# A change to a kernel

A Trainium2 kernel in raw Bass. Each change is traced through the code before it is run; then its result is given, and at the end why.

## The inputs

From the reference program:

~~~python
D_MODEL = 1024
BATCH = 1
SEQ = 1024
DEPTH = 1
DEC_BATCH = 8
DEC_SEQ = 1
PAST_LEN = 1024
PAGE_SIZE = 128
DIL_GROUPS = ((128, 1), (512, 4), (2048, 16))
N_GROUPS = len(DIL_GROUPS)
HEADS_PER_GROUP = 4
ATT_HEADS = N_GROUPS * HEADS_PER_GROUP
ATT_HEAD_DIM = 64
ATT_WIDTH = ATT_HEADS * ATT_HEAD_DIM
ATT_OUT_WIDTH = HEADS_PER_GROUP * ATT_HEAD_DIM
ALIBI_EXP = 8.0
DN_HEADS = 4
DN_HEAD_DIM = 128
DN_WIDTH = DN_HEADS * DN_HEAD_DIM
DN_CONV = 4
DN_CHUNK = 64
DT_MIN = 1e-3
DT_MAX = 1e-1
D_FF = 2816
FFN_CONV = 3
DEEPNORM_ALPHA = (2 * DEPTH) ** 0.25
DEEPNORM_BETA = (8 * DEPTH) ** -0.25
LN_EPS = 1e-5
RMS_EPS = 1e-6
OFF_DN_QKV = 3 * ATT_WIDTH
OFF_DN_Z = OFF_DN_QKV + 3 * DN_WIDTH
OFF_DN_BETA = OFF_DN_Z + DN_WIDTH
OFF_DN_A = OFF_DN_BETA + DN_HEADS
OFF_GATE = OFF_DN_A + DN_HEADS
IN_WIDTH = OFF_GATE + 2 * D_MODEL
kernel_name = 'hybrid_dilated_attn_gated_deltanet_convffn_deepnorm_step'
~~~

The reference program's inputs, by name, type and shape:

~~~text
x_prompt: float32 [1, 1024, 1024]
x_sample: float32 [8, 1, 1024]
cache_kv_w128: float32 [1, 8, 128, 2, 4, 64]
cache_kv_w512: float32 [1, 8, 512, 2, 4, 64]
cache_kv_w2048: float32 [1, 8, 1024, 2, 4, 64]
state_dn_conv: float32 [1, 8, 3, 1536]
state_dn_S: float32 [1, 8, 4, 128, 128]
state_ffn_conv: float32 [1, 8, 2, 2816]
w_in: float32 [1, 1024, 6408]
w_dn_conv: float32 [1, 4, 1536]
dn_a_log: float32 [1, 4]
dn_dt_bias: float32 [1, 4]
dn_onorm_w: float32 [1, 128]
w_att_out: float32 [1, 256, 1024]
w_dn_out: float32 [1, 512, 1024]
w_o: float32 [1, 1024, 1024]
ln1_g: float32 [1, 1024]
ln1_b: float32 [1, 1024]
w_up: float32 [1, 1024, 5632]
w_ffn_conv: float32 [1, 3, 2816]
b_ffn_conv: float32 [1, 2816]
w_down: float32 [1, 2816, 1024]
ln2_g: float32 [1, 1024]
ln2_b: float32 [1, 1024]
~~~

## The kernel

This version passes the check below. Parts that the changes do not touch are left out, as marked.

~~~python
import numpy as np
import concourse.bass as bass
from concourse import mybir
from contextlib import ExitStack
F32 = mybir.dt.float32
F32R = mybir.dt.float32r
ALU = mybir.AluOpType
ACT = mybir.ActivationFunctionType
AX = mybir.AxisListType
P = 128
D_MODEL, SEQ, SAMPLES = 1024, 1024, 8
D_FF = 2816
# ... lines 13 to 15 left out
DN_H, DN_D = 4, 128
# ... lines 17 to 35 left out
TILES = SEQ // P
PAST = (128, 512, 1024)
SKEYS = (8, 8, 4)
SK = sum(SKEYS)
# ... lines 40 to 59 left out
HB = P // 2
QB = HB // 2
D_TRI, D_NEG, D_ONE, D_LEV, D_IDQ, D_END = np.cumsum([0, P, P, P, 5 * QB, QB]).tolist()
def third(j):
    return slice(j * TW, (j + 1) * TW)
def build(nc, I, O):
    ctx = ExitStack()
    with ctx:
        def sem(name):
            return ctx.enter_context(nc.semaphore(name))
        def held(stack, name, shape, dt=F32):
            return stack.enter_context(nc.sbuf_tensor(name, shape, dt))
        att_scr = nc.dram_tensor("att_scr", [GROUPS, SEQ, HPG * 66], F32).ap()
        dn_scr = nc.dram_tensor("dn_scr", [16, P, TOK], F32).ap()
        g_scr = nc.dram_tensor("g_scr", [TILES, DN_H * P], F32).ap()
# ... lines 75 to 82 left out
        ident = cst[:, C_ID:C_ID + P]
# ... lines 84 to 110 left out
        with middle:
            oh = held(middle, "oh", [P, 6, TOK], F32R)
            ol = held(middle, "ol", [P, 6, TOK], F32R)
            keys = qkv[:, 0:SK // 4, 0:SEQ].rearrange("p t (j e) -> p t j e", e=256)
            vals = qkv[:, 6:6 + SK // 4, 0:SEQ].rearrange("p t (j e) -> p t j e", e=256)
# ... lines 116 to 120 left out
            with ExitStack() as zone:
# ... lines 122 to 124 left out
                ssc = held(zone, "ssc", [P, SK, 4])
                sbias = held(zone, "sbias", [P, SK, 4])
# ... lines 127 to 143 left out
            with part:
# ... lines 145 to 150 left out
                Xw, Loff, Yw = (held(part, n, [P, 4, HB]) for n in ("Xw", "Loff", "Yw"))
                LTq, XTq, Lo32, X, Y = (held(part, n, [P, 4, QB]) for n in ("LTq", "XTq", "Lo32", "X", "Y"))
                Lb = [held(part, f"Lb{n}", [P, 4, QB]) for n in range(2)]
                gT = held(part, "gT", [DN_H * TILES, P])
                qkt = held(part, "qkt", [P, 8, P])
                four = lambda ap: ap.rearrange("p (h k) -> p h k", h=4)
                XTf = four(XT[:])
# ... lines 158 to 186 left out
        B56 = ctx.enter_context(nc.psum_tensor("B56", [P, 2, 512], F32))
# ... lines 188 to 225 left out
        half_set = sem("half_set")
        values_in = sem("values_in")
        ss_ready, rs_ready = sem("ss_ready"), sem("rs_ready")
        cf_pe, cf_dve, cf_act = sem("cf_pe"), sem("cf_dve"), sem("cf_act")
        g_turned, g_stored, g_in = sem("g_turned"), sem("g_stored"), sem("g_in")
        decay_sum, decay_exp, decay_weighted = sem("decay_sum"), sem("decay_exp"), sem("decay_weighted")
        front_done = sem("front_done")
        squared, k_summed, k_rooted = sem("squared"), sem("k_summed"), sem("k_rooted")
        kd_ready, vp_ready, at_ready = sem("kd_ready"), sem("vp_ready"), sem("at_ready")
# ... lines 235 to 242 stand in the diff
        o_squared, o_summed, o_rooted, on_ready, on_done, of_ready, of_high, of_low = (
            sem("o_squared"), sem("o_summed"), sem("o_rooted"), sem("on_ready"), sem("on_done"), sem("of_ready"),
            sem("of_high"), sem("of_low"))
        ae_ready, ae_exp, ao_ready, ao_done, ao_high, ao_low = (
            sem("ae_ready"), sem("ae_exp"), sem("ao_ready"), sem("ao_done"), sem("ao_high"), sem("ao_low"))
# ... lines 248 to 254 stand in the diff
                for half in (0, 1):
                    yield i * 2 + (first + half), half, i
        def peeled(first, count):
            for n in range(first, first + count):
                yield n, n % 2, None
        def after(eng, s, n):
            if not (isinstance(n, int) and n <= 0):
                eng.wait_ge(s, n)
        def bulk(eng):
# ... lines 264 to 309 left out
        QUARTER = [slice(n * QB, (n + 1) * QB) for n in range(4)]
        def quarter_blocks(which=range(4)):
            for h in range(DN_H):
                for n in which:
                    yield h, n, QUARTER[n], slice(h * QB, (h + 1) * QB)
        QUARTERS = 18
        LEVELS = 6
        class Beside:
            def __init__(self, u, par, units, quarter, start_unit):
                self.u, self.par, self.units, self.quarter, self.start_unit, self.c = (
                    u, par, units, quarter, start_unit, 0)
            def run(self, n):
                end = min(self.c + n, QUARTERS * self.units)
                for c in range(self.c, end):
                    x, q = c // QUARTERS, c % QUARTERS
                    if q == 0:
                        self.start_unit(self.u + x, (self.par + x) % 2)
                    self.quarter(self.u + x, (self.par + x) % 2, q // 6, q % 6)
                self.c = end
            def rest(self):
                self.run(QUARTERS * self.units)
        def tiles():
            u = U_GATE + EARLY
# ... lines 333 to 339 stand in the diff
                    yield f, j, 2 * f + j
            for f in range(KT):
                yield f, 2, 2 * KT + f
        MIX_SLICE = 3 * U_MIX
        MIX_USED = 3 * (U_MIX - U_BRANCH)
        MIX_PAIRS = {17: ((0, 0), (0, 1)), 18: ((0, 2),), 19: ((0, 3),), 20: ((1, 0),), 21: ((1, 1),), 22: ((1, 2),)}
        MIX_AFFINE = {19: ((0, 0), (0, 1)), 20: ((0, 2), (0, 3)), 21: ((1, 0),), 22: ((1, 1),), 23: ((1, 2),)}
        def mix_weights(f):
            if f < 2:
                return wh[:, f, :], wl[:, f, :]
# ... lines 350 to 373 left out
        LN_BANKS = ((B34[:, 0, :], B34[:, 1, :]), (B56[:, 0, :], B56[:, 1, :]), (B34[:, 0, :], B34[:, 1, :]))
# ... lines 375 to 382 left out
        def _(sp):
# ... lines 384 to 406 left out
            def turned_out(f, par):
                sp.wait_ge(rows_turned, f + 1)
                for q in range(4):
                    dst = tok_scr[bass.ds(f, 1)].squeeze(0).rearrange("(n t) (q e) -> q t n e", t=QB, e=QB)[q]
                    sp.dma_start(dst, pre[QUARTER[q], par, 3:3 + SEQ].rearrange("t (n e) -> t n e", e=QB)).then_inc(
                        turned_stored[par], 16)
            def cached(n, dst, sems):
                g, t = ((0, 0), (0, 1), (2, 0), (1, 0), (1, 1))[n]
                a = dst is vals
                src = I[f"cache{g}"].rearrange("b (c j d) e -> (b c) j d e", c=16, d=DIL[g][1])
                sp.dma_start(dst[:, n], src[:, 4 * t:4 * t + 4, 0, 256 * a:256 * a + 256]).then_inc(sems, 16)
            for b, par, g, n, prev, kind in blocks_of(sp, next_bias):
                load(b + (U_BLK + 2), par)
                if isinstance(b, int) and b in (2 * BLOCKS + 4, 2 * BLOCKS + 5):
                    sp.wait_ge(kv_stored, 48)
                    for m in ((0, 1) if b == 2 * BLOCKS + 4 else (2, 3, 4)):
                        cached(m, keys, samp_in)
# ... lines 424 to 461 left out
                sp.dma_start(gate_scr[bass.ds(u - U_GATE, 1)].squeeze(0), gth[:, par, :]).then_inc(gate_stored[par], 16)
            def qk_rows(t):
                sp.dma_start(dqk[:, t % 2], dn_scr[0:8, :, t * P:(t + 1) * P].rearrange("f p t -> p f t")).then_inc(
                    dn_in, 16)
            def kq_turned(t):
                sp.dma_start(qkt[:], tok_scr[0:8, t * P:(t + 1) * P, :].rearrange("f t e -> t f e")).then_inc(kq_in, 16)
            def v_turned(t):
                sp.dma_start(dv[:], tok_scr[8:12, t * P:(t + 1) * P, :].rearrange("f t e -> t f e")).then_inc(v_in, 16)
            def decays(t):
# ... lines 471 to 485 stand in the diff
            gate_out(U_GATE + EARLY - 1, (EARLY - 1) % 2)
            for i, u, units in tiles():
                load(u + 2, u % 2)
                if i < TILES:
                    if i > 0:
                        sp.wait_ge(ao_low, i + 1)
                    sp.dma_start(abuf[:].rearrange("p g h c -> p g (h c)"),
                                 att_scr[:, i * P:(i + 1) * P, :].rearrange("g t c -> t g c")).then_inc(att_in, 16)
                if i > 0:
                    after(sp, of_ready, i - 1)
                    sp.dma_start(zin[:], dn_scr[12:16, :, (i - 1) * P:i * P].rearrange("f p t -> p f t")).then_inc(z_in, 16)
                if i + 1 < TILES:
                    sp.wait_ge(decay_weighted, i + 1)
                    decays(i + 1)
# ... lines 500 to 503 left out
                for x in range(1, units):
# ... lines 505 to 509 left out
                gate_out(u + units - 1, (u + units - 1) % 2)
# ... lines 511 to 576 left out
        def _(pool):
# ... lines 578 to 600 left out
            for i, u, units in tiles():
                if i < TILES:
                    norm_root(i)
                for x in range(units):
# ... lines 605 to 649 left out
        def _(pe):
            def products(dst, par, j, ks, x=None, first=True, last=True):
                hi, lo = x or (xh, xl)
                for n, (k, xk) in enumerate(ks):
                    w = slice(k * P, (k + 1) * P)
                    for m, (a, b) in enumerate(((wh, hi), (wl, hi), (wh, lo))):
                        col = b[:, j, xk, :] if hi is hh else b[:, xk, third(j)]
                        ins = nc.tensor.matmul(dst, a[:, par, w], col,
                                               start=first and n == 0 and m == 0,
                                               stop=last and n == len(ks) - 1 and m == 2)
                return ins
            def slice_start(u, par, j, n=KT):
                after(pe, taken, u * 3 + (j - 2))
                pe.wait_ge(w_lo, u + 1)
                return products(U[:, j, 0:TW], par, j, [(k, k) for k in range(n)], last=n == KT)
# ... lines 665 to 668 left out
            ba_bank = (B34[0:16, 0, 0:TW], B34[0:16, 1, 0:TW], B56[0:16, 0, 0:TW])
            for k in range(KT):
                w = slice(k * P, (k + 1) * P)
                first, last = k == 0, k == KT - 1
# ... lines 673 to 683 left out
                for j in range(THIRDS):
                    ins = nc.tensor.matmul(ba_bank[j], wbr[:, k, :], xl[:, k, third(j)], start=False, stop=last)
                if last:
                    ins.then_inc(ba_rows, 1)
                for j in range(THIRDS):
                    ins = nc.tensor.matmul(U[:, j, 0:TW], wh[:, 0, w], xl[:, k, third(j)], start=False, stop=last)
                    if last:
# ... lines 691 to 705 left out
            for b, par, g, n, prev, kind in blocks_of(pe):
# ... lines 707 to 722 left out
                for j in range(2):
                    ins = nc.tensor.transpose(B7[:, j * P:(j + 1) * P], v_st[:, j, :], ident)
# ... lines 725 to 729 left out
                for slot in range(HPG):
                    for part in range(parts):
                        c = ((slot % 2) * 2 + part) * P
                        ins = nc.tensor.transpose(B56[:, slot // 2, c:c + P], pb[:, slot, part, :], ident)
# ... lines 734 to 744 left out
            def start_unit(u, par):
                pe.wait_ge(w_lo, u + 1)
            def quarter(u, par, j, c):
# ... lines 748 to 756 left out
            beside = Beside(U_GATE, 0, EARLY, quarter, start_unit)
# ... lines 758 to 763 left out
            for n in range(18):
                dst = (B34, B56, B7)[n // 8]
                dst = dst[0:SAMPLES, n % 8 // 4, n % 4 * P:(n % 4 + 1) * P] if n < 16 else \
                    B7[0:SAMPLES, (n - 16) * P:(n - 15) * P]
                ins = nc.tensor.matmul(dst, qkv[:, n, SEQ:TOK], ident, start=True, stop=True)
            step(ins)
            beside.run(S_FILLS[0])
# ... lines 771 to 775 left out
            beside.run(S_FILLS[1])
# ... lines 777 to 781 left out
            nc.tensor.matmul(B56[0:DN_H * TILES, 0, 0:P], gall.rearrange("p t h -> p (t h)"), tri, start=True,
                             stop=True).then_inc(cf_pe, 1)
            beside.run(S_FILLS[2])
            pe.wait_ge(g_turned, 1)
            pe.wait_ge(samp_dve, 1)
            nc.tensor.matmul(B7[0:4, 0:P], sm[:, 0, :], ident, start=True, stop=True)
            ins = nc.tensor.matmul(B7[0:4, P:P + SAMPLES], sm[0:SAMPLES, 1, :], ident[0:SAMPLES, 0:SAMPLES],
# ... lines 789 to 791 left out
            step(nc.tensor.matmul(B34[0:SAMPLES, 0, 0:4], sm[0:4, 4:6, :].rearrange("p a c -> p (a c)"),
                                  ident[0:4, 0:4], start=True, stop=True))
            pe.wait_ge(samp_dve, 3)
            step(nc.tensor.matmul(B56[:, 0, 0:4], cst[0:SAMPLES, C_R:C_FOLD], sm[0:SAMPLES, 6, :],
                                  start=True, stop=True))
            beside.run(S_FILLS[3])
# ... lines 798 to 801 left out
            for n in range(3):
                nc.tensor.matmul(B7[0:SAMPLES, 0:256], ident[0:SAMPLES, 0:SAMPLES], self_p[:, n, :], start=False,
                                 stop=n == 2)
            nc.tensor.matmul(B7[0:SAMPLES, 256:260], rt[:], sm[:, 7, :], start=True, stop=False)
            for n in range(3):
                ins = nc.tensor.matmul(B7[0:SAMPLES, 256:260], ident[0:SAMPLES, 0:SAMPLES], self_s[:, n, :],
                                       start=False, stop=n == 2)
            step(ins)
            beside.run(S_FILLS[4])
            pe.wait_ge(samp_dve, 5)
            for n in range(2):
                ins = nc.tensor.matmul(B34[:, 1, n * SAMPLES:(n + 1) * SAMPLES], o8[:, n * P:(n + 1) * P],
                                       ident[0:SAMPLES, 0:SAMPLES], start=True, stop=True)
# ... lines 815 to 817 left out
            def turned(t):
                pe.wait_ge(on_ready, t + 1)
                for h, c in heads:
                    ins = nc.tensor.transpose(B7[:, c], of[:, h, :], ident)
# ... lines 822 to 834 left out
            def updates(t):
                pe.wait_ge(r_ready, t + 1)
                pe.wait_ge(xt_ready, (t + 1) * (LEVELS + 1))
# ... lines 838 to 850 left out
            for i, u, units in tiles():
                beside = Beside(u, u % 2, units, quarter, start_unit)
                f_turn, f_keys, f_mask, f_x, f_level, f_scan = FILLS[units]
                after(pe, xt_ready, i * (LEVELS + 1))
                if i > 1:
                    turned(i - 2)
                if i == TILES:
                    state_read(TILES - 1)
                    beside.run(5)
                    updates(TILES - 1)
                    beside.run(3)
                    outputs(TILES - 1)
                    beside.rest()
                    turned(TILES - 1)
                    break
                beside.run(f_keys)
                pe.wait_ge(dn_in, 16 * i + 16)
                after(pe, o_ready, i - 1)
                pe.wait_ge(ao_low, i + 1)
                for h, c in heads:
                    nc.tensor.matmul(B34[:, 0, c], dqk[:, i % 2, 4 + h, :], dqk[:, i % 2, 4 + h, :], start=True, stop=True)
                    ins = nc.tensor.matmul(B34[:, 1, c], dqk[:, i % 2, 4 + h, :], dqk[:, i % 2, h, :], start=True,
# ... lines 873 to 886 stand in the diff
                    if lv < LEVELS - 2:
                        for h, n, r, c in quarter_blocks():
                            ins = nc.tensor.matmul(B56[r, 1, c], Lb[(lv + 1) % 2][r, h, :], X[r, h, :], start=True,
                                                   stop=True)
                    elif lv == LEVELS - 2:
                        for h, n, r, c in quarter_blocks((0, 2)):
                            ins = nc.tensor.matmul(B56[QUARTER[n + 1], 1, c], Lo32[r, h, :], X[r, h, :], start=True,
                                                   stop=True)
                    else:
                        pe.wait_ge(xt_diag, i * 2 + 1)
                        for h in range(DN_H):
                            ins = nc.tensor.matmul(B56[HI, 1, h * HB:(h + 1) * HB], Loff[LO, h, :], Xw[LO, h, :],
                                                   start=True, stop=True)
                    ins.then_inc(y_done, 1)
                    if i > 0 and lv in (1, 3, 4):
                        if lv == 1:
                            beside.run(f_level[lv])
                        (state_read, updates, outputs)[lv // 2 if lv < 4 else 2](i - 1)
                    if lv == 5:
                        beside.run(f_level[lv])
                        pe.wait_ge(ao_ready, i + 1)
                        pe.wait_ge(s_ready, i + 1)
                        for n in range(2):
                            ins = nc.tensor.transpose(B34[:, 0, n * P:(n + 1) * P], ao[:].rearrange(
                                "p h e -> p (h e)")[:, n * P:(n + 1) * P], ident)
                        ins.then_inc(ao_done, 1)
                    if lv not in (1, 5) or i == 0 and lv == 1:
                        beside.run(f_level[lv] + (2 if i == 0 and lv in (1, 3, 4) else 0))
                    pe.wait_ge(y_taken, i * LEVELS + (lv + 1))
                    pe.wait_ge(xt_ready, i * (LEVELS + 1) + (lv + 1))
# ... lines 917 to 925 stand in the diff
                        for h, n, r, c in quarter_blocks((1,)):
                            ins = nc.tensor.matmul(B56[r, 0, c], XTq[r, h, :], Y[r, h, :], start=True, stop=True)
                        ins.then_inc(z_done, 1)
                        for h, n, r, c in quarter_blocks((1, 3)):
                            ins = nc.tensor.matmul(B7[QUARTER[n - 1], c], Y[r, h, :], XTq[r, h, :], start=True, stop=True)
                    else:
                        for h in range(DN_H):
                            ins = nc.tensor.matmul(B7[LO, h * HB:(h + 1) * HB], Yw[HI, h, :], XTf[HI, h, HB:P],
                                                   start=True, stop=True)
                    ins.then_inc(zt_done, 1)
                beside.rest()
            beside = Beside(U_BRANCH - BESIDE_SAMPLES, (U_BRANCH - BESIDE_SAMPLES) % 2, BESIDE_SAMPLES, quarter, start_unit)
            beside.run(12)
# ... lines 939 to 942 left out
            beside.run(3)
# ... lines 944 to 946 left out
            beside.run(3)
            pe.wait_ge(rs_ready, 1)
            nc.tensor.matmul(B34[:, 1, 64:128], s64[0:64, 1, 0:1].to_broadcast([64, P]), ident[0:64, 0:64], start=True,
                             stop=True).then_inc(ds_pe, 1)
            beside.run(5)
# ... lines 952 to 960 left out
            for n in range(8):
                h, b0 = n // 2, n % 2 * 4
                pe.wait_ge(ds_scaled, n + 1)
                bank = B56[:, n % 2, :]
# ... lines 965 to 973 left out
            beside.run(2)
            sample_out(7).then_inc(ds_o, 1)
            beside.run(2)
            pe.wait_ge(ds_act, 3)
            nc.tensor.matmul(B34[0:32, 1, 0:1], s64[:, 0, 0:32], one, start=True, stop=True).then_inc(ds_pe, 1)
            beside.run(3)
            pe.wait_ge(rs_ready, 2)
            nc.tensor.matmul(B34[:, 1, 64:96], s64[0:32, 1, 1:2].to_broadcast([32, P]), ident[0:32, 0:32], start=True,
                             stop=True).then_inc(ds_pe, 1)
            beside.rest()
            dbank = (B34[:, 0, :], B34[:, 1, :], B56[:, 0, :])
# ... lines 985 to 1011 left out
            def ln_spread(ln, j):
                pe.wait_ge(ln_root, ln * THIRDS + j + 1)
                for w in range(SPOTS):
                    ins = nc.tensor.matmul(spread[j][1][:, w * SPOT:(w + 1) * SPOT],
                                           lst[0:SPOT, j, 8 + w:9 + w].to_broadcast([SPOT, P]), ident[0:SPOT, 0:SPOT],
# ... lines 1017 to 1022 left out
            def last_later(u, n, before, last, count, read=None):
                pe.wait_ge(w_lo, u + 1)
                for j in range(THIRDS):
# ... lines 1026 to 1028 left out
                    products(U[:, j, 0:TW], 0, j, [(k, k) for k in range(n - 1)], (xh, xl), last=False)
                pe.wait_ge(last, count)
# ... lines 1031 to 1033 left out
            def mix_products(f, j, s, ks, first=True, last=True):
                a, b = mix_weights(f)
                for k in ks:
                    c = slice(k * P, (k + 1) * P)
                    for m, (w, x) in enumerate(((a, xh), (b, xh), (a, xl))):
                        ins = nc.tensor.matmul(U[:, s % 3, 0:TW], w[:, c], x[:, k, third(j)],
                                               start=first and k == ks[0] and m == 0, stop=last and k == ks[-1] and m == 2)
                return ins
            for f, j, s in mix_slices():
                pe.wait_ge(used, MIX_USED + s - 2)
                pe.wait_ge(w_lo, U_MIX + f + 1)
                if s < 2:
                    mix_products(f, j, s, range(KT - 1), last=False)
# ... lines 1047 to 1054 left out
                if beside:
                    mix_products(f, j, s, range(4), last=False)
# ... lines 1057 to 1061 left out
            def ffn_slice(dst, par, j, ks, first=True, last=True):
                ins = products(dst, par, j, all_k[ks], (hh, hl), first, last)
                if last:
                    ins.then_inc(slice_done, 1)
            def first_tile():
                pe.wait_ge(w_lo, U_FFN + 1)
                for j in range(THIRDS):
# ... lines 1069 to 1082 left out
                    ffn_slice(OPEN_B[j], 1, j, slice(0, 5), last=False)
# ... lines 1084 to 1132 left out
        def _(act):
# ... lines 1134 to 1137 left out
            def high(u, par):
                act.wait_ge(w_in[par], (u - par) * 8 + 16)
                after(act, slice_done, u * 3 - 3)
                nc.scalar.activation(wh[:, par, :], stage[:, par, :], ACT.Copy).then_inc(w_hi, 1)
            def take(u, j, dst):
                act.wait_ge(slice_done, u * 3 + (j + 1))
                nc.scalar.activation(dst, U[:, j, 0:TW], ACT.Copy).then_inc(taken, 1)
            high(0, 0)
            for i, (a, b) in enumerate(X_PIECES):
                act.wait_ge(x_in[i], 16)
                for k in range(a, b):
                    nc.scalar.activation(xh[:, k, :], xraw[:, k, :], ACT.Copy).then_inc(x_hi, 1)
                if i == 0:
                    act.wait_ge(wba_in, 16)
                    nc.scalar.activation(wbr[:, :, 0:8], wba[:], ACT.Copy).then_inc(wba_split, 1)
# ... lines 1153 to 1166 left out
            for b, par, g, n, prev, kind in blocks_of(act):
# ... lines 1168 to 1182 left out
                nc.scalar.activation(vtok[:, par, :], B7[:, 0:256], ACT.Copy).then_inc(v_taken, 1)
# ... lines 1184 to 1194 left out
                if parts == 2:
                    src, dst = B56[:, :, :], pts[:].rearrange("p (a c) k -> p a (c k)", a=2)
                else:
                    src = B56[:].rearrange("p a (c t k) -> p a c t k", t=2, k=P)[:, :, :, 0, :]
                    dst = pts[:].rearrange("p (a c t) k -> p a c t k", a=2, t=2)[:, :, :, 0, :]
                nc.scalar.activation(dst, src, ACT.Copy).then_inc(pt_taken, 1)
# ... lines 1201 to 1214 left out
            def start_unit(u, par):
                high(u + 1, 1 - par)
            def quarter(u, par, j, c):
# ... lines 1218 to 1222 left out
            beside = Beside(U_GATE, 0, EARLY, quarter, start_unit)
# ... lines 1224 to 1227 left out
            nc.scalar.activation(flat[:, 0:1024], B34[0:SAMPLES, :, :], ACT.Copy)
            nc.scalar.activation(flat[:, 1024:2048], B56[0:SAMPLES, :, :], ACT.Copy)
            nc.scalar.activation(flat[:, 2048:2304], B7[0:SAMPLES, 0:256], ACT.Copy).then_inc(samp_act, 1)
            act.wait_ge(samp_act, 1)
            nc.scalar.activation(sq[:, :, 0, :], sq[:, :, 0, :], ACT.Copy, scale=HD ** -0.5).then_inc(samp_act, 1)
            beside.run(S_FILLS[0])
            act.wait_ge(samp_pe, 2)
            nc.scalar.activation(qb[:, 0:2, :], B34[:, 0, :], ACT.Copy)
            nc.scalar.activation(qb[:, 2, :], B34[:, 1, 0:256], ACT.Copy).then_inc(samp_act, 1)
            beside.run(S_FILLS[1])
            act.wait_ge(cf_pe, 1)
            nc.scalar.activation(gT[:], B56[0:DN_H * TILES, 0, 0:P], ACT.Copy).then_inc(g_turned, 1)
# ... lines 1240 to 1243 left out
            nc.scalar.activation(onh[:], cst[:, C_ON:C_ON + 1], ACT.Copy, scale=0.5).then_inc(cf_act, 1)
            beside.run(S_FILLS[2])
# ... lines 1246 to 1248 left out
            nc.scalar.activation(ssc[:], ssc[:], ACT.Exp)
            nc.scalar.activation(self_s[:], self_s[:], ACT.Exp).then_inc(samp_act, 1)
            def decay_of(t):
                act.wait_ge(decay_sum, t + 1)
                for h in range(DN_H):
                    ins = nc.scalar.activation(ET[:, h, :], ET[:, h, :], ACT.Exp,
                                               bias=cf[:, 4, t * DN_H + h:t * DN_H + h + 1])
                ins.then_inc(decay_exp, 1)
            def squares(t):
# ... lines 1258 to 1266 stand in the diff
            nc.scalar.activation(oh[:, 0:2, SEQ:TOK], osp, ACT.Copy).then_inc(ao_high, 1)
            act.wait_ge(samp_dve, 5)
            squares(0)
            beside.rest()
            def decayed_out(t):
                act.wait_ge(ks_done, t + 1)
                after(act, of_low, t)
                for h in range(DN_H):
                    ins = nc.scalar.activation(of[:, h, :], B34[:, 1, h * P:(h + 1) * P], ACT.Identity, bias=0.0,
                                               scale=cf[:, 1, t * DN_H + h:t * DN_H + h + 1])
                ins.then_inc(qs_taken, 1)
            def update_of(t):
                act.wait_ge(u_done, t + 1)
                nc.scalar.activation(us[:], B34[:, 0, :], ACT.Copy, scale=-1.0).then_inc(u_taken, 1)
# ... lines 1281 to 1286 left out
            def value_sides(t):
                act.wait_ge(k_rooted, t + 1)
                act.wait_ge(v_in, 16 * t + 16)
                for h in range(DN_H):
                    ins = nc.scalar.activation(vp[:, t % 2, h, :], dv[:, h, :], ACT.Identity, bias=0.0,
                                               scale=rn[:, 2, h:h + 1])
                ins.then_inc(vp_ready, 1)
            def out_squares(t):
                act.wait_ge(o_ready, t + 1)
                nc.scalar.activation(sqq[:], of[:], ACT.Square).then_inc(o_squared, 1)
# ... lines 1297 to 1304 stand in the diff
                    decayed_out(TILES - 1)
                    beside.run(5)
                    update_of(TILES - 1)
                    beside.run(3)
                    out_squares(TILES - 1)
                    beside.rest()
                    out_high(TILES - 1)
                    break
                if i > 1:
# ... lines 1314 to 1321 stand in the diff
                    if lv < LEVELS - 1:
                        nc.scalar.activation(Y[:], four(B56[:, 1, 0:4 * QB]), ACT.Copy).then_inc(y_taken, 1)
                    else:
                        nc.scalar.activation(Yw[HI], four(B56[HI, 1, 0:4 * HB]), ACT.Copy).then_inc(y_taken, 1)
                    if lv == LEVELS - 2:
                        act.wait_ge(x_added, i * (LEVELS - 1) + lv)
                        act.wait_ge(xt_ready, i * (LEVELS + 1) + (lv + 1))
                        after(act, u_done, i)
                        for n in range(2):
                            nc.scalar.activation(Xw[QUARTER[n], :, n * QB:(n + 1) * QB], X[QUARTER[n]], ACT.Copy)
                        for n in (2, 3):
                            ins = nc.scalar.activation(XTf[QUARTER[n], :, n * QB:(n + 1) * QB], XTq[QUARTER[n]], ACT.Copy)
                        ins.then_inc(xt_diag, 1)
                        for n in (0, 1):
                            ins = nc.scalar.activation(XTf[QUARTER[n], :, n * QB:(n + 1) * QB], XTq[QUARTER[n]], ACT.Copy)
                        ins.then_inc(xt_diag, 1)
                    if i > 0 and lv == 1:
                        decayed_out(i - 1)
                    if i > 0 and lv == 3:
                        update_of(i - 1)
                    beside.run(f_level[lv] + (2 if i == 0 and lv in (1, 3, 4) else 0))
                    if lv == 0:
                        act.wait_ge(ae_ready, i + 1)
                        nc.scalar.activation(amx[:, 1:4, :], amx[:, 1:4, :], ACT.Exp).then_inc(ae_exp, 1)
                    if lv == 2:
                        key_sides(i)
# ... lines 1348 to 1353 stand in the diff
                act.wait_ge(ao_done, i + 1)
                nc.scalar.activation(oh[:, 0:2, i * P:(i + 1) * P], B34[:, 0, 0:256].rearrange(
                    "p (n k) -> p n k", n=2), ACT.Copy).then_inc(ao_high, 1)
                if i + 1 < TILES:
                    squares(i + 1)
                beside.rest()
            beside = Beside(U_BRANCH - BESIDE_SAMPLES, (U_BRANCH - BESIDE_SAMPLES) % 2, BESIDE_SAMPLES, quarter, start_unit)
            beside.run(12)
            nc.scalar.activation(babuf[0:SAMPLES, 6, TILES, :], babuf[0:SAMPLES, 1, TILES, :], ACT.Exp).then_inc(
                ds_act, 1)
            beside.run(3)
# ... lines 1365 to 1367 left out
            beside.run(10)
# ... lines 1369 to 1372 left out
            nc.scalar.activation(oh[:, 2:6, SEQ:TOK], sof[:], ACT.Copy).then_inc(of_high, 1)
            def merge_high(f):
                for j in range(THIRDS):
                    act.wait_ge(merged, f * 3 + (j + 1))
                    nc.scalar.activation(xh[:, bass.ds(f, 1), third(j)].squeeze(1), cc[:, third(j)], ACT.Copy,
# ... lines 1378 to 1385 left out
            def affine(ln, j, q):
# ... lines 1387 to 1392 left out
                if ln == 0:
                    act.wait_ge(ln_aff, j * PAIRS + q + 1)
                    act.wait_ge(slice_done, MIX_SLICE + 2 * KT + 4 + 2 * j)
                    nc.scalar.activation(hh[:, j, two(q), :], acc[:, two(q), third(j)], ACT.Copy).then_inc(h_high, 1)
            def mix_high(f):
                act.wait_ge(w_in[f % 2], (U_MIX + f - f % 2) * 8 + 16)
                nc.scalar.activation(mix_weights(f)[0], stage[:, f % 2, :], ACT.Copy).then_inc(w_hi, 1)
            def ffn_high(n):
                act.wait_ge(w_in[n], U_FFN * 8 + 16)
                act.wait_ge(slice_done, MIX_SLICE + 2 * KT + n + 1)
                nc.scalar.activation(wh[:, n, :], stage[:, n, :], ACT.Copy).then_inc(w_hi, 1)
# ... lines 1404 to 1415 left out
            def open_copy(j):
                act.wait_ge(slice_done, U_FFN * 3 + 2 * j + 1)
                nc.scalar.activation(ab[:, 2 + j * TW:2 + (j + 1) * TW], OPEN_A[j], ACT.Copy).then_inc(a_taken, 1)
# ... lines 1419 to 1424 left out
            for n, f0, u0, before in pieces():
                for p, par, i in ffn_tiles(act, f0, n):
# ... lines 1427 to 1430 left out
                    for j in range(0 if opening(f0, p) else THIRDS):
                        act.wait_ge(slice_done, u * 3 + (j + 1))
                        nc.scalar.activation(ab[:, 2 + j * TW:2 + (j + 1) * TW], U[:, j, 0:TW], ACT.Copy).then_inc(
# ... lines 1434 to 1439 left out
                    for j in range(THIRDS):
                        act.wait_ge(f_prod, F * 3 + (THIRDS + j + 1))
                        nc.scalar.activation(xh[:, bass.ds(p, 1), third(j)].squeeze(1), cc[:, third(j)],
                                             ACT.Copy).then_inc(f_high, 1)
# ... lines 1444 to 1448 left out
            for u in range(U_LAST + 1, UNITS):
# ... lines 1450 to 1455 left out
                nc.scalar.activation(dwh[:, n, :], src, ACT.Copy).then_inc(w_hi, 1)
# ... lines 1457 to 1466 left out
        def _(dve):
# ... lines 1468 to 1479 left out
            for j in range(THIRDS):
                src = (B34[0:16, 0, 0:TW], B34[0:16, 1, 0:TW], B56[0:16, 0, 0:TW])[j]
# ... lines 1482 to 1582 left out
            st.link(nc.vector.tensor_reduce(self_s[:], self_p[:].rearrange("b g (h e) -> b g h e", e=HD), AX.X, ALU.add))
# ... lines 1584 to 1590 left out
            for n, (t, m) in enumerate(CACHED):
# ... lines 1592 to 1594 left out
                st.link(nc.vector.tensor_reduce(scores(t, m), sixteen(k), AX.X, ALU.add))
                if n == 0:
                    dve.wait_ge(cf_act, 1)
                    st.link(nc.vector.tensor_copy(cf[:, 0, 0:32], B7[:, 0:32]))
                    nc.vector.tensor_tensor(cf[:, 3, 0:32], B7[:, 32:64], cf[:, 0, 0:32], ALU.subtract).then_inc(cf_dve, 1)
                    nc.vector.tensor_scalar(cf[:, 4, 0:32], cf[:, 0, 0:32], -1.0, None, ALU.mult).then_inc(cf_dve, 1)
            st.link(nc.vector.tensor_tensor(ssc[:], ssc[:], sbias[:], ALU.add))
            nc.vector.tensor_reduce(sm[0:SAMPLES, 1, :], self_s[:].rearrange("b g h -> b h g"), AX.X, ALU.max)
            mark(nc.vector.tensor_reduce(sm[:, 0, :], ssc[:].rearrange("p k h -> p h k"), AX.X, ALU.max))
            same = lambda ap: ap.unsqueeze(1).to_broadcast([P, DN_H, P])
# ... lines 1605 to 1611 stand in the diff
            st.link(nc.vector.tensor_reduce(m48, B7[0:4, 0:P].rearrange("p (b c) -> p b c", c=16), AX.X, ALU.max))
            mark(nc.vector.tensor_tensor(n48, B7[0:4, P:P + SAMPLES], m48, ALU.max))
            dve.wait_ge(samp_pe, 4)
            mark(nc.vector.tensor_copy(sm[0:SAMPLES, 6, :], B34[0:SAMPLES, 0, 0:4]))
            dve.wait_ge(samp_pe, 5)
            dve.wait_ge(samp_dve, 3)
            st.link(nc.vector.tensor_copy(sm[:, 8, :], B56[:, 0, 0:4]))
            st.link(nc.vector.tensor_tensor(ssc[:], ssc[:], sm[:, 8, :].unsqueeze(1).to_broadcast([P, SK, 4]),
                                            ALU.subtract))
            st.link(nc.vector.tensor_tensor(self_s[:], self_s[:], sm[0:SAMPLES, 6, :].unsqueeze(1).to_broadcast(
# ... lines 1622 to 1628 stand in the diff
                st.link(nc.vector.tensor_tensor(v, v, wide(scores(t, m), HD), ALU.mult))
                st.link(nc.vector.tensor_reduce(og[:, n, :], vals[:, t:t + m].rearrange("p t j e -> p e t j"), AX.XY,
                                                ALU.add))
# ... lines 1632 to 1637 stand in the diff
                                         B7[0:SAMPLES, 0:256].rearrange("b (h e) -> b h e", e=HD),
                                         sm[0:SAMPLES, 9, :].unsqueeze(2).to_broadcast([SAMPLES, 4, HD]), ALU.mult))
            dve.wait_ge(ao_high, 1)
            nc.vector.tensor_tensor(ol[:, 0:2, SEQ:TOK], B34[:, 1, 0:2 * SAMPLES].rearrange("p (n b) -> p n b", n=2),
                                    oh[:, 0:2, SEQ:TOK].bitcast(F32), ALU.subtract).then_inc(ao_low, 1)
            dve.wait_ge(ao_low, 1)
            nc.vector.memset(XT[:], 0.0)
            nc.vector.memset(Xw[LO], 0.0)
            nc.vector.memset(S[:], 0.0).then_inc(s_ready, 1)
            dve.wait_ge(cf_act, 3)
# ... lines 1648 to 1652 left out
            fourth = lambda c: dcst[:, c:c + QB].unsqueeze(1).to_broadcast([P, DN_H, QB])
            lev = lambda n: fourth(D_LEV + n * QB)
# ... lines 1655 to 1658 left out
            def key_norms(t):
                dve.wait_ge(squared, t * 2 + 1)
                dn.link(nc.vector.tensor_reduce(small(0), sqk[:], AX.X, ALU.add))
# ... lines 1662 to 1665 left out
            def query_norms(t):
                dve.wait_ge(squared, t * 2 + 2)
                dn.link(nc.vector.tensor_reduce(small(5), qkt[:, 0:4, :], AX.X, ALU.add))
                dn.link(nc.vector.tensor_scalar(small(6 + t % 2), small(5), 4.0 * DN_D * RMS_EPS,
                                                4.0 * DN_D * RMS_EPS * RMS_EPS, ALU.mult, ALU.add))
            def masks(t):
                eg, ekd = coefs(t)[1], coefs(t)[3]
                dve.wait_ge(decay_exp, t + 1)
                nc.vector.tensor_tensor(small(11), small(4), ekd, ALU.mult)
                nc.vector.tensor_tensor(Ew[:], ET[:], per_head(small(4)), ALU.mult).then_inc(decay_weighted, 1)
                if t > 1:
                    out_gated(t - 2)
                dve.wait_ge(decay_weighted, t + 1)
                dve.wait_ge(front_done, t + 1)
                for r in QUARTER:
                    ins = nc.vector.tensor_tensor(LTq[r], LT4[r, :, r], Ew[r, :, r], ALU.mult)
                dn.link(ins)
# ... lines 1683 to 1688 stand in the diff
            def late_masks(t):
                nc.vector.scalar_tensor_tensor(Loff[LO], LT4[LO, :, HB:P], -1.0, Ew[LO, :, HB:P], ALU.mult, ALU.mult)
                nc.vector.tensor_tensor(heads4(ATm[:, t % 2]), AT4, Ew[:], ALU.mult).then_inc(at_ready, 1)
            def residual(t):
                eg = coefs(t)[1]
                dve.wait_ge(ks_done, t + 1)
                dve.wait_ge(vp_ready, t + 1)
                dn.link(nc.vector.tensor_tensor(heads4(us[:]), LT4, per_head(eg), ALU.mult))
                nc.vector.tensor_tensor(heads4(us[:]), heads4(us[:]), vp[:, t % 2], ALU.subtract).then_inc(r_ready, 1)
            def decayed_state(t):
# ... lines 1699 to 1705 left out
            def out_norms(t):
                dve.wait_ge(o_squared, t + 1)
                dn.link(nc.vector.tensor_reduce(small(8), sqq[:], AX.X, ALU.add))
# ... lines 1709 to 1722 left out
            for i, _, _ in tiles():
# ... lines 1724 to 1732 left out
                    out_gated(TILES - 1)
                    out_low(TILES - 1)
                    break
                if i > 1:
                    out_scaled(i - 2)
                masks(i)
                for lv in range(LEVELS):
                    if lv + 2 < LEVELS - 1:
                        after(dve, y_done, i * LEVELS + lv)
# ... lines 1742 to 1757 stand in the diff
                            r = QUARTER[n]
                            ins = nc.vector.tensor_copy(XTf[r, :, (n + 1) * QB:(n + 2) * QB], four(B7[r, 0:4 * QB]))
                        ins.then_inc(xt_ready, 1)
                    else:
                        after(dve, u_done, i)
                        nc.vector.tensor_copy(XTf[LO, :, HB:P], four(B7[LO, 0:4 * HB])).then_inc(xt_ready, 1)
                    if lv == 0:
                        if i > 1:
                            out_low(i - 2)
                        dve.wait_ge(att_in, i * 16 + 16)
# ... lines 1768 to 1774 left out
                    if lv == 2:
# ... lines 1776 to 1780 left out
                        if i + 1 < TILES:
                            decay_rows(i + 1)
# ... lines 1783 to 1803 left out
            eye8 = ident[0:SAMPLES, 0:SAMPLES].unsqueeze(2).to_broadcast([SAMPLES, SAMPLES, DN_H])
# ... lines 1805 to 1824 left out
            def decayed(n):
# ... lines 1826 to 1828 left out
                nc.vector.tensor_tensor(sdv[:, n % 2], same(ident), by(5, 0), ALU.mult).then_inc(ds_scaled, 1)
            decayed(0)
            for n in range(8):
# ... lines 1832 to 1835 left out
                st.link(nc.vector.tensor_tensor(sdv[:, n % 2], heads4(B56[:, n % 2, :]), by(4, 32), ALU.mult))
# ... lines 1837 to 1850 left out
            dbank = (B34[:, 0, :], B34[:, 1, :], B56[:, 0, :])
# ... lines 1852 to 1977 left out
def layout(x):
# ... lines 1979 to 2049 left out
    sbias, k0 = np.zeros((P, SK, 4), f), 0
# ... lines 2051 to 2061 left out
    r, c = q % QB, np.arange(QB)[None]
    for i in range(5):
        n = 1 << i
        dc[:, D_LEV + i * QB:D_LEV + (i + 1) * QB] = -1.0 * ((r // (2 * n) == c // (2 * n)) & (c // n % 2 == 1) & (r // n % 2 == 0))
# ... lines 2066 to 2095 left out
    ins = {name[3:]: nc.dram_tensor(name, a.shape, mybir.dt.from_np(a.dtype), kind="ExternalInput").ap()
           for name, a in arrays.items()}
# ... lines 2098 to 2102 left out
~~~

## The check

Each version is built for the chip and then run in the instruction-level simulator with its race detector on. The run must end, and the outputs must be finite and agree with the reference within bounds. A version can fail by a data race, a semaphore race, a deadlock, NaN or inf, wrong values, a read of memory that it has not written, or a refusal by the build. The simulator fills memory that was never written with NaN and refuses most reads of bytes that still belong to an earlier tile. The race detector takes semaphore waits and drains, with what follows from them, as order. Queue order serves between TensorE's matmuls and transposes, except in the row-tile case below; on another engine it does not order a compute instruction's write after an earlier compute instruction's read, whatever the distance. It also counts as data races, when nothing orders them, two engines on one PSUM bank and 32-partition quadrant, reads included; two matmuls from different row tiles of one tiling mode into one bank and quadrant; and two Pool instructions in which different Q7 cores both read or both write the same 16 partitions, the cores being counted from each operand's start partition. A wait on an engine's compute instruction covers its earlier compute instructions. Most reads of SBUF or PSUM bytes last written under another tensor's name are refused, padding included.

## Change 1, to the kernel above

~~~diff
--- before.py
+++ after.py
@@ -235,8 +235,8 @@
         rows_turned, kq_in, v_in = sem("rows_turned"), sem("kq_in"), sem("v_in")
         turned_stored = [sem("turned_stored0"), sem("turned_stored1")]
         lb_ready, xt_ready, xt_diag = sem("lb_ready"), sem("xt_ready"), sem("xt_diag")
-        x_done, x_taken, y_done, y_taken, z_done, x_added, zt_done = (
-            sem("x_done"), sem("x_taken"), sem("y_done"), sem("y_taken"), sem("z_done"), sem("x_added"), sem("zt_done"))
+        x_turned, y_done, y_taken, z_done, x_added, zt_done = (
+            sem("x_turned"), sem("y_done"), sem("y_taken"), sem("z_done"), sem("x_added"), sem("zt_done"))
         ks_done, r_ready, qs_taken, u_done, u_taken, od_done, o_ready, s_ready = (
             sem("ks_done"), sem("r_ready"), sem("qs_taken"), sem("u_done"), sem("u_taken"), sem("od_done"),
             sem("o_ready"), sem("s_ready"))
@@ -248,7 +248,7 @@
         gate_stored, dn_step, shifted, state_stored = (
             [sem("gate_stored0"), sem("gate_stored1")], sem("dn_step"), sem("shifted"), sem("state_stored"))
         GT = (0, 12, 6)
-        S_FILLS = (5, 3, 21, 27, 4)
+        S_FILLS = (5, 3, 21, 33, 4)
         ALL_QKV = 3 * U_DN
         def pairs(eng, first, count):
             with eng.Fori(0, count // 2) as i:
@@ -333,7 +333,7 @@
             for i, n in enumerate(BESIDE_TILE):
                 yield i, u, n
                 u += n
-        FILLS = {1: (0, 0, 4, 1, (2, 0, 2, 0, 0, 2), 2), 2: (0, 0, 8, 2, (2, 1, 2, 1, 1, 3), 4)}
+        FILLS = {1: (0, 0, 4, 0, (2, 0, 2, 2, 0, 2), 2), 2: (0, 0, 8, 0, (3, 1, 3, 2, 1, 3), 4)}
         def mix_slices():
             for f in range(KT):
                 for j in (0, 1):
@@ -471,15 +471,17 @@
                 sp.dma_start(ET[:].rearrange("p h q -> p (h q)"), g_scr[t:t + 1, :].to_broadcast([P, DN_H * P])).then_inc(
                     g_in, 16)
             load(U_GATE + 2, 0)
-            for n in range(SK // 4):
+            for n in range(2):
                 cached(n, vals, values_in)
+            sp.wait_ge(g_turned, 1)
+            sp.dma_start(g_scr.rearrange("t (h q) -> (t h) q", h=DN_H), gT[:]).then_inc(g_stored, 16)
+            for n in range(2, SK // 4):
+                cached(n, vals, values_in)
+            sp.wait_ge(g_stored, 16)
+            decays(0)
             kq_turned(0)
             qk_rows(0)
             v_turned(0)
-            sp.wait_ge(g_turned, 1)
-            sp.dma_start(g_scr.rearrange("t (h q) -> (t h) q", h=DN_H), gT[:]).then_inc(g_stored, 16)
-            sp.wait_ge(g_stored, 16)
-            decays(0)
             for x in range(EARLY - 1):
                 load(U_GATE + 3 + x, (x + 1) % 2)
                 gate_out(U_GATE + x, x % 2)
@@ -873,14 +875,10 @@
                                            stop=True)
                 ins.then_inc(front_done, 1)
                 beside.run(f_mask)
-                pe.wait_ge(xt_ready, i * (LEVELS + 1) + 1)
-                for h, n, r, c in quarter_blocks():
-                    ins = nc.tensor.matmul(B56[r, 0, c], XTq[r, h, :], ident[r, r], start=True, stop=True)
-                ins.then_inc(x_done, 1)
                 beside.run(f_x)
                 for lv in range(LEVELS):
                     if lv == 0:
-                        pe.wait_ge(x_taken, i + 1)
+                        pe.wait_ge(x_turned, i + 1)
                         pe.wait_ge(lb_ready, i + 1)
                     else:
                         pe.wait_ge(x_added, i * (LEVELS - 1) + lv)
@@ -917,9 +915,6 @@
                     if lv == 0:
                         after(pe, of_ready, i - 1)
                     if lv < LEVELS - 2:
-                        for h, n, r, c in quarter_blocks():
-                            ins = nc.tensor.matmul(B56[r, 0, c], XTq[r, h, :], Y[r, h, :], start=True, stop=True)
-                        ins.then_inc(z_done, 1)
                         for h, n, r, c in quarter_blocks():
                             ins = nc.tensor.matmul(B7[r, c], Y[r, h, :], XTq[r, h, :], start=True, stop=True)
                     elif lv == LEVELS - 2:
@@ -1258,9 +1253,9 @@
                 act.wait_ge(kq_in, 16 * t + 16)
                 nc.scalar.activation(sqk[:], qkt[:, 4:8, :], ACT.Square, scale=0.5).then_inc(squared, 1)
                 nc.scalar.activation(qkt[:, 0:4, :], qkt[:, 0:4, :], ACT.Square, scale=0.5).then_inc(squared, 1)
+            beside.run(S_FILLS[3])
             act.wait_ge(cf_dve, 2)
             decay_of(0)
-            beside.run(S_FILLS[3])
             beside.run(S_FILLS[4])
             act.wait_ge(samp_pe, 7)
             osp = B34[:, 1, 0:2 * SAMPLES].rearrange("p (n b) -> p n b", n=2)
@@ -1297,8 +1292,14 @@
             def out_high(t):
                 act.wait_ge(of_ready, t + 1)
                 nc.scalar.activation(oh[:, 2:6, t * P:(t + 1) * P], of[:], ACT.Copy).then_inc(of_high, 1)
+            def start_unless_last(last):
+                def start(u, par):
+                    if u != last:
+                        start_unit(u, par)
+                return start
             for i, u, units in tiles():
-                beside = Beside(u, u % 2, units, quarter, start_unit)
+                last = u + units - 1
+                beside = Beside(u, u % 2, units, quarter, start_unless_last(last if i < TILES else None))
                 f_turn, f_keys, f_mask, f_x, f_level, f_scan = FILLS[units]
                 if i == TILES:
                     out_high(TILES - 2)
@@ -1314,8 +1315,6 @@
                     out_high(i - 2)
                 beside.run(f_keys)
                 beside.run(f_mask)
-                act.wait_ge(x_done, i + 1)
-                nc.scalar.activation(X[:], four(B56[:, 0, 0:4 * QB]), ACT.Copy).then_inc(x_taken, 1)
                 beside.run(f_x)
                 for lv in range(LEVELS):
                     act.wait_ge(y_done, i * LEVELS + (lv + 1))
@@ -1348,6 +1347,8 @@
                     if lv == 3 and i + 1 < TILES:
                         decay_of(i + 1)
                     if lv == 4:
+                        start_unit(last, last % 2)
+                    if lv == 5:
                         value_sides(i)
                 if i > 0:
                     out_squares(i - 1)
@@ -1605,7 +1606,6 @@
             def decay_rows(t):
                 dve.wait_ge(g_in, 16 * t + 16)
                 nc.vector.tensor_tensor(ET[:], ET[:], same(dcst[:, D_NEG:D_NEG + P]), ALU.add).then_inc(decay_sum, 1)
-            decay_rows(0)
             dve.wait_ge(samp_pe, 3)
             m48 = sm[0:4, 2:4, :].rearrange("p a c -> p (a c)")
             n48 = sm[0:4, 4:6, :].rearrange("p a c -> p (a c)")
@@ -1622,7 +1622,7 @@
                 [SAMPLES, 3, 4]), ALU.subtract))
             assert st.n == SMALL_S
             dve.wait_ge(samp_act, 4)
-            dve.wait_ge(values_in, 16 * 3)
+            dve.wait_ge(values_in, 16 * 5)
             st.link(nc.vector.tensor_reduce(sm[:, 7, :], ssc[:].rearrange("p k h -> p h k"), AX.X, ALU.add))
             for n, (t, m) in enumerate(CACHED):
                 v = sixteen(vals[:, t:t + m])
@@ -1632,6 +1632,7 @@
             mark(nc.vector.tensor_tensor(self_p[:].rearrange("b g (h e) -> b g h e", e=HD),
                                          sq[:, :, 2, :].rearrange("b g (h e) -> b g h e", e=HD),
                                          wide(self_s[:], HD), ALU.mult))
+            decay_rows(0)
             dve.wait_ge(samp_pe, 6)
             st.link(nc.vector.reciprocal(sm[0:SAMPLES, 9, :], B7[0:SAMPLES, 256:260]))
             mark(nc.vector.tensor_tensor(o8.rearrange("b (h e) -> b h e", e=HD),
@@ -1683,6 +1684,9 @@
                 dn.link(nc.vector.tensor_tensor(XTq[:], LTq[:], lev(0), ALU.mult))
                 nc.vector.tensor_tensor(XTq[:], XTq[:], fourth(D_IDQ), ALU.add).then_inc(xt_ready, 1)
                 nc.vector.tensor_tensor(Lb[1][:], LTq[:], lev(1), ALU.mult).then_inc(lb_ready, 1)
+                dve.wait_ge(xt_ready, t * (LEVELS + 1) + 1)
+                nc.vector.transpose(X[:].rearrange("p h k -> p (h k)"), XTq[:].rearrange("p h k -> p (h k)")).then_inc(
+                    x_turned, 1)
                 for n in (0, 2):
                     r, c = QUARTER[n], QUARTER[n + 1]
                     nc.vector.scalar_tensor_tensor(Lo32[r], LT4[r, :, c], -1.0, Ew[r, :, c], ALU.mult, ALU.mult)
@@ -1742,16 +1746,16 @@
                         dn.link(nc.vector.tensor_tensor(Lb[lv % 2][:], LTq[:], lev(lv + 2), ALU.mult))
                     if lv == 0:
                         late_masks(i)
-                    if lv < LEVELS - 1:
-                        dve.wait_ge(z_done, i * (LEVELS - 1) + (lv + 1))
-                        if lv < LEVELS - 2:
-                            nc.vector.tensor_tensor(X[:], X[:], four(B56[:, 0, 0:4 * QB]), ALU.add).then_inc(x_added, 1)
-                        else:
-                            r = QUARTER[1]
-                            nc.vector.tensor_copy(Xw[r, :, 0:QB], four(B56[r, 0, 0:4 * QB])).then_inc(x_added, 1)
+                    if lv == LEVELS - 2:
+                        dve.wait_ge(z_done, i + 1)
+                        r = QUARTER[1]
+                        nc.vector.tensor_copy(Xw[r, :, 0:QB], four(B56[r, 0, 0:4 * QB])).then_inc(x_added, 1)
                     dve.wait_ge(zt_done, i * LEVELS + (lv + 1))
                     if lv < LEVELS - 2:
                         nc.vector.tensor_tensor(XTq[:], XTq[:], four(B7[:, 0:4 * QB]), ALU.add).then_inc(xt_ready, 1)
+                        dve.wait_ge(xt_ready, i * (LEVELS + 1) + (lv + 2))
+                        nc.vector.transpose(X[:].rearrange("p h k -> p (h k)"),
+                                            XTq[:].rearrange("p h k -> p (h k)")).then_inc(x_added, 1)
                     elif lv == LEVELS - 2:
                         after(dve, u_done, i)
                         for n in (0, 2):
~~~

### Trace

1. The diff, hunk by hunk.
- Semaphores: `x_done`, `x_taken` go and `x_turned` comes.
- `S_FILLS[3]` goes from 27 to 33. `FILLS` has new quarter counts.
- SP: the g_scr store and its `g_turned` wait move ahead of three cached value loads, and with `decays(0)` ahead of `kq_turned`, `qk_rows`, `v_turned`.
- PE: the identity matmuls of XTq into B56 bank 0 go; level 0 waits `x_turned`. The B56 bank 0 products for lv 0..3 go with their `z_done`.
- ACT: `decay_of(0)` moves after `S_FILLS[3]`. The last unit's `start_unit` of each tile is deferred to lv 4, and `value_sides` moves to lv 5. The X copy goes.
- DVE: `decay_rows(0)` moves later, and `values_in` is awaited at 80. `nc.vector.transpose` writes X from XTq in `masks` and at lv 0..3. The `z_done` wait stays at lv 4 only.

2. Is the transpose the right value? QB = 32, so XTq and X are [128, 4, 32], viewed as [128, 128]. The Trainium skill (VectorE, the three transpose paths) states that the Vector transpose gives a 4×4 grid of independently transposed 32×32 blocks in SBUF. Block (quarter n, head h) is exactly `XTq[r, h, :]`, so X[r, h] becomes its transpose, what the identity matmul gave. The update was X += XTq.T @ Y, beside XTq += Y.T @ XTq; these are transposes of each other. Transposing the new XTq gives the same X up to rounding. Both operands are F32, SBUF, same start partition.

3. Counts. `xt_ready` per tile: one in `masks`, lv 0..3 four, lv 4 one, lv 5 one: 7 = LEVELS + 1. The new wait in `masks` is 7t + 1; at lv it is 7i + lv + 2. Tile 0 waits 1, then 2, 3, 4, 5; tile 7 waits 50, then 51..54. Each equals the increment just issued. `x_added`: four transposes plus the Xw copy = 5 per tile, matching `i * (LEVELS - 1) + lv` on PE and ACT. `z_done`: once per tile, awaited at i + 1. `x_turned`: once, awaited at i + 1.

4. Does the transpose's read of XTq race with the next write of XTq on DVE, since queue order does not cover it? The lv 0 write follows `zt_done` 6i + 1; PE issued that after `pe.wait_ge(x_turned, i + 1)`. The lv 1 write follows zt_done 6i + 2, after PE's wait `x_added` 5i + 1. Lv 2 and 3 follow the pattern. The lv 3 transpose is covered by PE's lv 4 wait 5i + 4, which precedes the `zt_done` that DVE awaits before the next tile's masks.

5. Does a transpose overwrite X while it is read? At lv 0..3 the y matmul read X earlier on PE than the zt matmul, and DVE waited that zt_done. In tile i+1's masks the last readers are the lv 4 matmul and ACT's `Xw` copies. PE at lv 5 waits `xt_diag` 2i + 1, whose increment follows the Xw copies, and then posts the zt_done DVE takes. ACT's second XTq copy group precedes the lv 5 `y_taken`, which PE awaits before that same zt_done. All ordered.

6. Removed waits on PE. B56 bank 0 is now first written at lv 4 in a tile. Its last visible reader is DVE's Xw copy of the tile before, signalled by `x_added` 5i, and PE waits later values. In tile 0 the last sample read, the `sm[:, 8, :]` copy, lies earlier on DVE than `x_turned`. Lb[1] is written before the first transpose and `lb_ready` is also awaited; Lb[0] at lv 0 lies before the lv 0 transpose, so `x_added` covers it. Lo32 is written after the first transpose, before x_added 5i + 4. `late_masks` still precedes the lv 0 x_added, as before, so `state_read`'s reuse of B34 keeps that order.

7. Row tiles: lv 3 writes B7[r] from row tile r; lv 4 writes B7[QUARTER[n-1]] from another. Between them stand zt_done, DVE's transpose and PE's x_added wait. B56 bank 1 has `y_taken` and the following waits between levels. No overlap is left.

8. Deferred `start_unit(last)` = `high(last + 1)`, which waits `slice_done` 3·last. Can PE be stuck before it? For two units, i > 0, both engines count 0 + 8 + 0 + 3 + 1 + 3 + 2 + 1 = 18 by lv 4: the whole of unit last-1. PE runs its lv 4 share before waiting `y_taken`, and ACT posted y_taken earlier in lv 4, so no cycle. For i = 0 the additions make 24; quarters of unit `last` need w_lo last + 1, from `high(last)` at the preceding start. On PE, unit last + 1 is wanted only by the next tile. For one unit the wait is on the previous tile's slices, finished by `rest()`. In tile TILES the argument is None, so every start runs. The order of w_hi increments stays ascending. SP's loads in the tile reach last + 2 and need unit `last` split at most. Pool's unit body is left out; `norm_root(i)` stands ahead of it, so `k_rooted` does not depend on the deferral.

9. `value_sides` at lv 5 reads rn[:, 2] and dv. It still precedes `squares(i + 1)`; DVE's `key_norms(i + 1)` waits that squaring, so rn is not renewed early. `residual(i)` is for the next tile, after vp_ready. The refill of dv is in lines left out.

10. SP and samples. SK // 4 = 5, split 2 + 3, and the wait of 80 is the full total, as the Trainium skill's DMA page demands for data landed. `g_turned` depends on cf_pe and eight quarters, not on values, and load(U_GATE + 2) precedes the wait. So moving three loads behind it makes no cycle. `decays(0)` still follows g_stored 16. `decay_rows(0)` awaits g_in; ACT's `decay_of(0)` needs decay_sum, and DVE reaches it with samp_act 4 posted before S_FILLS[3]. PE's samp_dve 4 mark stands before decay_rows. `mark` and `st` counts are unchanged.

11. S_FILLS up to the fourth entry: 62 quarters against 56; both cross 54 and stay under 72, so no new unit start is demanded.

12. Weighing: no step reached a fault. The riskiest access is the transpose reading XTq just before XTq is rewritten, closed by PE's `x_turned` / `x_added` waits ahead of each zt_done. The remaining doubt lies in the Pool and SP lines left out. The forecast is a pass.

Verdict before the run: it passes the check (chance of passing: 85 in 100).

### Result

The version passed the check. It also gave the right result on a Trainium2 chip.

## Why change 1 passed

A near version failed with a semaphore race:

~~~text
SemaphoreRace: DVE (I-13226) waits for semaphore $194 values_in >= 48, which can be met by SP (I-479) (incremented it to 16), SP (I-480) (incremented it to 32), SP (I-483) (incremented it to 48) and also by SP (I-483) (incremented it to 48), SP (I-484) (incremented it to 64), SP (I-485) (incremented it to 80): on hardware the wait may pass after either.
~~~

From that version to this one:

~~~diff
--- before.py
+++ after.py
@@ -1623,5 +1623,5 @@
             assert st.n == SMALL_S
             dve.wait_ge(samp_act, 4)
-            dve.wait_ge(values_in, 16 * 3)
+            dve.wait_ge(values_in, 16 * 5)
             st.link(nc.vector.tensor_reduce(sm[:, 7, :], ssc[:].rearrange("p k h -> p h k"), AX.X, ALU.add))
             for n, (t, m) in enumerate(CACHED):
~~~

The easiest place to break was the wait before the sample value work on Vector. SP issues `cached(n, vals, values_in)` five times (SK // 4 = 5), 16 each, 80 in all, and Vector then reads `vals`. The near version differs only in waiting for `16 * 3`. Its message shows increments I-479, I-480, I-483, I-484 and I-485, and that 48 can be met by different sets of them. `16 * 5` can be met only by all five. That wait-for-the-full-total rule matches the Trainium skill's DMA page: increments of DMAs in flight on one semaphore mix, and only the full count means landed.

The kernel before the change also waited for 48 and passed. Likely its protection was `decay_rows(0)`, which stood earlier on Vector and waited `g_in`. SP issued that DMA after all five loads, which may be why the check accepted 48. The change moves `decay_rows(0)` behind the value work, so the full count must carry the order alone. No run isolates that move (not run).

For X, the 32×32 block transpose gives the transpose of each `XTq[r, h, :]`, and PE's `x_turned` and `x_added` waits order its read against the next write of XTq.

The trace in hindsight. Step 10 decided it: five loads, and "the wait of 80 is the full total". It did not say that moving `decay_rows(0)` takes the earlier `g_in` wait away from in front of the value reads, which is likely why 48 had sufficed. Steps 8 and 9 name Pool's unit body and the refill of dv as left out; step 6 also relies on unprinted PE lines for who uses B56 bank 0. The pass settles those doubts for the simulator. The chip run gave the right result, which does not prove every ordering.

To carry over. When a change moves an earlier wait past a consumer, check whether that wait had been covering a partial count on a DMA semaphore; if several DMAs share it, the remaining wait needs the total of all of them except those whose increments are ordered after the wait or after the increments it counts.
